# A change to a kernel

A Trainium2 kernel in Tile. Each change is traced through the code before it is run; then its result is given, and at the end why.

## The inputs

From the reference program:

~~~python
D_MODEL = 2048
BATCH = 1
SEQ = 256
DEPTH = 2
HEAD_DIM = 64
N_Q_HEADS = 16
N_KV_HEADS = 4
Q_PER_KV = N_Q_HEADS // N_KV_HEADS
ATTN_WIDTH = N_Q_HEADS * HEAD_DIM
KV_WIDTH = N_KV_HEADS * HEAD_DIM
WINDOW = 128
BLOCK = 128
ROPE_THETA = 10000.0
SGU_GROUPS = 8
SGU_GROUP_DIM = 128
SGU_WIDTH = SGU_GROUPS * SGU_GROUP_DIM
CHUNK = 128
N_BRANCHES = 2
D_FF = ((-(-8 * D_MODEL // 3) + 255) // 256) * 256
IN_WIDTH = ATTN_WIDTH + 2 * KV_WIDTH + 2 * SGU_WIDTH + N_BRANCHES * D_MODEL
EPS = 1e-6
kernel_name = "hybrid_gated_swa_sgu_block"
_drawn_inputs = setup_inputs
def setup_inputs(seed: int = 0) -> dict:
    key = jax.random.key(seed)
    ks = jax.random.split(key, 17)
    D = D_MODEL
    def nrm(k, shape, scale):
        return jax.random.normal(k, shape, jnp.float32) * scale
    return {
        "x": nrm(ks[0], (BATCH, SEQ, D), 1.0),
        "mix_norm": 1.0 + nrm(ks[1], (DEPTH, D), 0.02),
        "w_in": nrm(ks[2], (DEPTH, D, IN_WIDTH), D ** -0.5),
        "q_norm": 1.0 + nrm(ks[3], (DEPTH, HEAD_DIM), 0.02),
        "k_norm": 1.0 + nrm(ks[4], (DEPTH, HEAD_DIM), 0.02),
        "sinks": nrm(ks[5], (DEPTH, N_Q_HEADS), 0.5),
        "sgu_ln_g": 1.0 + nrm(ks[6], (DEPTH, SGU_WIDTH), 0.02),
        "sgu_ln_b": nrm(ks[7], (DEPTH, SGU_WIDTH), 0.02),
        "w_spatial": nrm(ks[8], (DEPTH, SGU_GROUPS, CHUNK, CHUNK), 0.5 * CHUNK ** -0.5),
        "b_spatial": 1.0 + nrm(ks[9], (DEPTH, SGU_GROUPS, CHUNK), 0.02),
        "w_attn_branch": nrm(ks[10], (DEPTH, ATTN_WIDTH, D), ATTN_WIDTH ** -0.5),
        "w_sgu_branch": nrm(ks[11], (DEPTH, SGU_WIDTH, D), SGU_WIDTH ** -0.5),
        "w_out": nrm(ks[12], (DEPTH, D, D), D ** -0.5),
        "ffn_norm": 1.0 + nrm(ks[13], (DEPTH, D), 0.02),
        "w_gate": nrm(ks[14], (DEPTH, D, D_FF), D ** -0.5),
        "w_up": nrm(ks[15], (DEPTH, D, D_FF), D ** -0.5),
        "w_down": nrm(ks[16], (DEPTH, D_FF, D), D_FF ** -0.5),
    }
def setup_inputs(seed=0):
    import zlib
    import numpy as np
    out = dict(_drawn_inputs(seed))
    spreads = {}
    factors = {'mix_norm': 4.044,
     'q_norm': 8.0,
     'k_norm': 8.0,
     'sinks': 197.044,
     'sgu_ln_g': 24.456,
     'sgu_ln_b': 24.146,
     'b_spatial': 5.525,
     'ffn_norm': 10.292}
    for name, (base, spread) in spreads.items():
        noise = np.random.default_rng([zlib.crc32(name.encode()), seed]).standard_normal(out[name].shape)
        drawn = base * np.exp(spread * noise) if base else spread * noise
        out[name] = __import__('jax').numpy.asarray(drawn.astype(out[name].dtype))
    for name, factor in factors.items():
        out[name] = (out[name] * factor).astype(out[name].dtype)
    return out
~~~

## The kernel

This version passes the check below. Parts that the changes do not touch are left out, as marked.

~~~python
from contextlib import ExitStack
import concourse.bass as bass
import concourse.tile as tile
from concourse import mybir
from concourse.masks import make_identity
from concourse._compat import with_exitstack
F32 = mybir.dt.float32
F32R = mybir.dt.float32r
AF = mybir.ActivationFunctionType
ALU = mybir.AluOpType
AX = mybir.AxisListType
P = 128
NT = 2
S = P * NT
D = 2048
DEPTH = 2
# ... lines 17 to 19 left out
QW = NQ * HD
KVW = NKV * HD
G = 8
SW = G * P
FF = 5632
CW = 512
# ... lines 26 to 40 stand in the diff
def hybrid_trunk(ctx: ExitStack, tc: tile.TileContext, x, mix_norm, w_in, q_norm, k_norm, sinks,
                 sgu_ln_g, sgu_ln_b, w_spatial, b_spatial, w_attn_branch, w_sgu_branch, w_out,
                 ffn_norm, w_gate, w_up, w_down, cosine, sine, out):
# ... lines 44 to 56 stand in the diff
    def nm(s):
        uid[0] += 1
        return f"{s}_{uid[0]}"
    def slot(shape, dt=F32, name="s"):
        return big.tile(shape, dt, tag="s4", name=nm(name))
    def temp(shape=(P, CW), name="t"):
# ... lines 63 to 116 stand in the diff
    stream = Stream()
    steps = []
# ... lines 119 to 126 stand in the diff
            with tc.issue_after(stream.last.ins):
                fn()
    xs = const.tile([P, NT, D], F32, name="xs")
    for c in range(NCH):
        for t in range(NT):
            nc.sync.dma_start(xs[:, t, c * CW:(c + 1) * CW],
                              x[0, t * P:(t + 1) * P, c * CW:(c + 1) * CW])
        stream.load(LOAD_BY[c])
# ... lines 135 to 141 left out
    nc.scalar.activation(table, warm[:, :1], AF.Copy)
    pw_ = ps_at.tile([P, P], F32, tag="at", name="pwarm")
    for i in range(N_WARM):
        nc.tensor.matmul(pw_, warm, warm, start=True, stop=True)
    pf = ps_at.tile([P, CW], F32, tag="at", name="pf")
    nc.tensor.transpose(pf[:, :16], first_rows, ident[:16, :16])
    first_cols = const.tile([P, 16], F32, name="first_cols")
    nc.vector.tensor_copy(first_cols, pf[:, :16])
    neg_half = const.tile([P, 24], F32, name="neg_half")
    nc.gpsimd.memset(neg_half, -0.5)
    def bcast(dst, row):
# ... lines 153 to 217 stand in the diff
            self.ss = [tiny(NCH, f"ss{t}", 2) for t in range(NT)]
            self.units = [None] * NCH
        def squares(self, c):
            for t in range(NT):
# ... lines 222 to 230 stand in the diff
                v = tiny(1, f"var{t}", 2)
                nc.vector.tensor_reduce(out=v, in_=self.ss[t], axis=AX.X, op=ALU.add)
                nc.vector.tensor_scalar(out=v, in0=v, scalar1=1.0 / D, scalar2=EPS, op0=ALU.mult, op1=ALU.add)
                r_ = tiny(1, f"rstd{t}", 2)
                rsqrt(r_, v, 1)
                rh = tiny(1, f"rhalf{t}", 2)
                nc.vector.tensor_scalar(out=rh, in0=r_, scalar1=0.5, scalar2=None, op0=ALU.mult)
                rr = tiny(1, f"rr{t}", 2)
                nc.vector.tensor_tensor(out=rr, in0=r_, in1=rh, op=ALU.mult)
                self.r.append(r_)
                self.rh.append(rh)
                self.rr.append(rr)
    norm = Norm(first_cols)
    norm.unit(0, True)
    stream.split(W_SPLIT)
    after(1, lambda: norm.unit(1, True))
    after(3, lambda: norm.unit(2, True))
    after(5, lambda: norm.unit(3, True))
    for c in range(NCH):
        after(3 + c, lambda c=c: norm.squares(c))
    after(7, lambda: norm.finish())
    mask = const.tile([P, S], F32, name="mask")
# ... lines 253 to 261 left out
    NB = DEPTH * D // P
    NV = 2 * NB + DEPTH * G
# ... lines 264 to 268 left out
    def mix_cols(l):
        return vcols[:, l * 16:(l + 1) * 16]
    def ffn_cols(l):
        return vcols[:, NB + l * 16:NB + (l + 1) * 16]
    def columns():
        pv = ps_tr.tile([P, CW], F32, tag="tr", name="pv")
        nc.tensor.transpose(pv[:, :NV], vrows, ident[:NV, :NV])
        nc.vector.tensor_copy(vcols, pv[:, :NV])
    after(11, columns)
    H2 = HD // 2
    class Layer:
        def __init__(self, l):
            self.l = l
            self.wr = [None] * 2
            self.gn = lay.tile([P, 2, HD], F32, tag="gn", name=f"gn{l}")
            bcast(self.gn[:, 0, :], q_norm[l])
# ... lines 285 to 292 stand in the diff
                self.wr[i] = wr_ = temp((P, 4, P), "wsraw")
                eng.dma_start(wr_, w_spatial[l, 4 * i:4 * i + 4].rearrange("g i j -> i g j"))
# ... lines 295 to 302 stand in the diff
        def tables(self):
            l, gn = self.l, self.gn
            self.nsnk = lay.tile([P, NQ], F32, tag="nsnk", name=f"nsnk{l}")
            nc.vector.tensor_scalar(out=self.nsnk, in0=self.snk, scalar1=-1.0, scalar2=None, op0=ALU.mult)
            nc.vector.tensor_scalar(out=gn[:, 0, :], in0=gn[:, 0, :], scalar1=HD ** -0.5, scalar2=None, op0=ALU.mult)
            self.rope = []
            for i in range(2):
                ca = lay.tile([P, NT, 2, H2], F32, tag=f"ca{i}", name=f"ca{l}_{i}")
                sa = lay.tile([P, NT, 2, H2], F32, tag=f"sa{i}", name=f"sa{l}_{i}")
                for t in range(NT):
                    for hf in range(2):
                        g_same = gn[:, i, hf * H2:(hf + 1) * H2]
                        g_other = gn[:, i, (1 - hf) * H2:(2 - hf) * H2]
                        nc.vector.tensor_tensor(out=ca[:, t, hf, :], in0=cs[:, t, :], in1=g_same, op=ALU.mult)
                        nc.vector.scalar_tensor_tensor(out=sa[:, t, hf, :], in0=sn[:, t, :],
                                                       scalar=-1.0 if hf == 0 else 1.0, in1=g_other,
# ... lines 319 to 325 stand in the diff
                    nc.tensor.transpose(pw[:, g, :], self.wr[b][:, g, :], ident)
                nc.vector.tensor_copy(self.wsT[:, 4 * b:4 * b + 4, :], pw)
    layer = [None] * DEPTH
# ... lines 329 to 339 stand in the diff
    class Attention:
        def __init__(self, pl):
            self.pl = pl
            self.qT = [None] * 2
            self.att = [None] * 2
            self.attT = [None] * 2
            self.live = {}
        def rotate(self, src, n, rope, outs):
            ca, sa = rope
            v3 = src.rearrange("p t (n d) -> p t n d", d=HD)
            sq = slot([P, NT, n, HD], name="sq")
            rq = tiny(NT * n, "rq")
            def norms():
                nc.scalar.activation(sq.rearrange("p t n d -> p t (n d)"), src, AF.Square)
                ssq = tiny(NT * n, "ssq")
                nc.vector.tensor_reduce(out=ssq, in_=sq.rearrange("p t n d -> p (t n) d"), axis=AX.X, op=ALU.add)
                nc.vector.tensor_scalar(out=ssq, in0=ssq, scalar1=1.0 / HD, scalar2=EPS, op0=ALU.mult, op1=ALU.add)
                rsqrt(rq, ssq, NT * n)
            def scaled():
                nc.vector.tensor_tensor(
                    out=v3, in0=v3, op=ALU.mult,
                    in1=rq.rearrange("p (t n) -> p t n", n=n).unsqueeze(3).to_broadcast([P, NT, n, HD]))
            def swapped():
                for hf in range(2):
                    nc.vector.tensor_tensor(
                        out=sq[:, :, :, hf * H2:(hf + 1) * H2], in0=v3[:, :, :, (1 - hf) * H2:(2 - hf) * H2],
                        in1=sa[:, :, hf, :].unsqueeze(2).to_broadcast([P, NT, n, H2]), op=ALU.mult)
            def straight():
                nc.vector.tensor_tensor(
                    out=v3, in0=v3, op=ALU.mult,
                    in1=ca.rearrange("p t a h -> p t (a h)").unsqueeze(2).to_broadcast([P, NT, n, HD]))
            def joined():
                for o in (outs or [v3]):
                    nc.vector.tensor_tensor(out=o, in0=v3, in1=sq, op=ALU.add)
            for i, step in enumerate((norms, scaled, swapped, straight, joined)):
                after(1 + i, step)
        def keys(self, kv):
            self.kv = kv
# ... lines 378 to 395 stand in the diff
            snk, nsnk = self.pl.snk, self.pl.nsnk
            pr = slot([P, 2, 2, S], name="pr")
            for j in range(2):
                pscore = ps_at.tile([P, 2, S], F32, tag="at", name=nm("psc"))
                for i in range(2):
                    pair = 2 * g + i
                    nc.tensor.matmul(pscore[:, i, :nk],
                                     self.qT[pair // 4][j * HD:(j + 1) * HD, pair % 4, t * P:(t + 1) * P],
                                     self.kT[j * HD:(j + 1) * HD, g, :nk], start=True, stop=True)
                nc.vector.tensor_tensor(out=pr[:, :, j, :nk], in0=pscore[:, :, :nk],
                                        in1=mk.unsqueeze(1).to_broadcast([P, 2, nk]), op=ALU.add)
# ... lines 407 to 410 left out
            nc.vector.scalar_tensor_tensor(out=nm_, in0=mx, scalar=-1.0, in1=nsnk[:, 4 * g:4 * g + 4],
                                           op0=ALU.mult, op1=ALU.min)
            es = tiny(4, "es")
            nc.vector.tensor_tensor(out=es, in0=nm_, in1=snk[:, 4 * g:4 * g + 4], op=ALU.add)
# ... lines 415 to 419 left out
            nc.vector.tensor_tensor(out=den, in0=den, in1=es, op=ALU.add)
            rd = tiny(4, "rd")
            nc.vector.reciprocal(out=rd, in_=den)
            after(5, lambda: self.weights(t, g, pr4, rd))
        def weights(self, t, g, pr4, rd):
            pT = []
            for kb in range(t + 1):
                pt = ps_tr.tile([P, 4, P], F32, tag="tr", name=nm("ppt"))
                for h in range(4):
                    nc.tensor.transpose(pt[:, h, :], pr4[:, h, kb * P:(kb + 1) * P], ident)
                pT_ = temp((P, 4, P), "pT")
                nc.scalar.activation(pT_, pt, AF.Copy)
                pT.append(pT_)
            after(3, lambda: self.values(t, g, pT, rd))
        def values(self, t, g, pT, rd):
            po = ps_at.tile([P, 4, HD], F32, tag="at", name=nm("po"))
            for h in range(4):
                for kb in range(t + 1):
                    nc.tensor.matmul(po[:, h, :], pT[kb][:, h, :],
                                     self.kv[:, kb, KVW + g * HD:KVW + (g + 1) * HD],
# ... lines 440 to 443 left out
    class Spatial:
        def __init__(self, pl, nrm):
            self.pl, self.nrm = pl, nrm
            self.vt, self.sguT = [None] * 2, [None] * 2
        def gelu(self, ps, dst, t):
# ... lines 449 to 455 left out
            nc.vector.scalar_tensor_tensor(out=dst[:, t, :], in0=sq, scalar=1.0, in1=xh,
                                           op0=ALU.add, op1=ALU.mult)
        def v(self, c, ps):
            self.vt[c] = vt = slot([P, NT, CW], name="v")
            for t in range(NT):
                after(1 + t, lambda t=t: self.gelu(ps, vt, t))
                after(4 + 3 * t, lambda t=t: self.center(c, t))
        def center(self, c, t):
# ... lines 464 to 471 left out
            nc.vector.tensor_scalar(out=ve, in0=mv2[:, :, 1], scalar1=EPS, scalar2=None, op0=ALU.add)
            rv = tiny(4, "rv")
            rsqrt(rv, ve, 4)
            for g in range(4):
                nc.vector.tensor_scalar(out=vt[:, t, g * P:(g + 1) * P], in0=vt[:, t, g * P:(g + 1) * P],
                                        scalar1=mv[:, 2 * g:2 * g + 1], scalar2=rv[:, g:g + 1],
                                        op0=ALU.subtract, op1=ALU.mult)
            sl = slice(c * CW, (c + 1) * CW)
            nc.vector.tensor_tensor(out=vt[:, t, :], in0=vt[:, t, :], in1=self.pl.lng[:, sl], op=ALU.mult)
            nc.vector.tensor_tensor(out=vt[:, t, :], in0=vt[:, t, :], in1=self.pl.lnb[:, sl], op=ALU.add)
        def u(self, c, ps):
            ut = slot([P, NT, CW], name="u")
            for t in range(NT):
                after(1 + t, lambda t=t: self.gelu(ps, ut, t))
            for b in range(2):
                after(12 + 3 * b, lambda b=b: self.mix(c, b, ut))
            after(20 + 16 * c, lambda: transposed(self.sguT, c, ut))
        def mix(self, c, b, ut):
            pg = ps_at.tile([P, 2, NT, P], F32, tag="at", name=nm("psg"))
            for i in range(2):
                g = 4 * c + 2 * b + i
                o = (2 * b + i) * P
                nc.tensor.matmul(pg[:, i], self.pl.wsT[:, g, :], self.vt[c][:, :, o:o + P], start=True, stop=True)
            for i in range(2):
                g = 4 * c + 2 * b + i
                o = (2 * b + i) * P
                u = ut[:, :, o:o + P]
# ... lines 499 to 590 stand in the diff
def kernel(**inputs):
    import numpy as _np
    import concourse.bacc as _bacc
    import concourse.tile as _tile
    from concourse import mybir as _mybir
# ... lines 596 to 598 left out
    def give(name, a):
        arrays[f"in_{name}_dram"] = a
        args.append(nc.dram_tensor(f"in_{name}_dram", a.shape, _mybir.dt.from_np(a.dtype), kind="ExternalInput").ap())
    for name in _INS:
        give(name, _np.ascontiguousarray(inputs[name]))
    pos = _np.arange(S, dtype=_np.float32)
# ... lines 605 to 608 left out
    for i, (shape, dtype) in enumerate(_OUTS):
        dt = _mybir.dt.from_np(_np.dtype(dtype))
        args.append(nc.dram_tensor(f"out_{i}_dram", shape, dt, kind="ExternalOutput").ap())
# ... lines 612 to 615 left out
~~~

## The check

Each version is built for the chip and then run in the instruction-level simulator with its race detector on. The run must end, and the outputs must be finite and agree with the reference within bounds. A version can fail by a data race, a semaphore race, a deadlock, NaN or inf, wrong values, a read of memory that it has not written, or a refusal by the build. The simulator fills memory that was never written with NaN and refuses most reads of bytes that still belong to an earlier tile. Tile gives a tile its slot at its first write; tiles of one tag take their slots in the order in which the code first writes them, while other ready work may be reordered; a deadlock over slots is found when the kernel is built.

## Change 1, to the kernel above

~~~diff
--- before.py
+++ after.py
@@ -26,15 +26,19 @@
 NCH = D // CW
 EPS = 1e-6
 B = 32
-W_LOAD = 5
-W_SPLIT = 3
+CW2 = 2 * CW
+W_LOAD = 4
+W_SPLIT = 5
 N_WARM = 8
-TT = 1
+N_BIG = 23
+G_WAIT = 8
 K_TURN = 7
 Q_TURN = 7
-Q_FIRST = 12
-Q_STEP = 5
-LOAD_BY = (1, 3, 4, 4)
+Q_FIRST = 19
+Q_STEP = 4
+LOAD_BY = (1, 1, 2, 2)
+ROUNDS = ((0, 1, 2, 3), (4, 5, 6, 7), (8, 9, 10))
+M_OUT, M_FFN, M_DOWN = 1, 1, 1
 GELU_A = 0.044715
 GELU_C = 0.7978845608028654
 @with_exitstack
@@ -44,13 +48,13 @@
     nc = tc.nc
     const = ctx.enter_context(tc.tile_pool(name="const", bufs=1))
     lay = ctx.enter_context(tc.tile_pool(name="lay", bufs=1))
-    big = ctx.enter_context(tc.tile_pool(name="big", bufs=29))
-    wraw = ctx.enter_context(tc.tile_pool(name="wraw", bufs=4))
-    wsp = ctx.enter_context(tc.tile_pool(name="wsp", bufs=3))
-    tmp = ctx.enter_context(tc.tile_pool(name="tmp", bufs=5))
-    turned = ctx.enter_context(tc.tile_pool(name="turned", bufs=TT))
+    big = ctx.enter_context(tc.tile_pool(name="big", bufs=N_BIG))
+    wraw = ctx.enter_context(tc.tile_pool(name="wraw", bufs=W_LOAD))
+    wsp = ctx.enter_context(tc.tile_pool(name="wsp", bufs=W_SPLIT))
+    tmp = ctx.enter_context(tc.tile_pool(name="tmp", bufs=4))
+    turned = ctx.enter_context(tc.tile_pool(name="turned", bufs=1))
     small = ctx.enter_context(tc.tile_pool(name="small", bufs=4))
-    ps_acc = ctx.enter_context(tc.tile_pool(name="ps_acc", bufs=4, space=bass.MemoryType.PSUM))
+    ps_acc = ctx.enter_context(tc.tile_pool(name="ps_acc", bufs=1, space=bass.MemoryType.PSUM))
     ps_tr = ctx.enter_context(tc.tile_pool(name="ps_tr", bufs=2, space=bass.MemoryType.PSUM))
     ps_at = ctx.enter_context(tc.tile_pool(name="ps_at", bufs=2, space=bass.MemoryType.PSUM))
     uid = [0]
@@ -63,54 +67,113 @@
         return tmp.tile(list(shape), F32, tag="t2", name=nm(name))
     def tiny(n, name, bufs=None):
         return small.tile([P, n], F32, tag=f"{name}{n}", name=nm(name), bufs=bufs)
-    def cols_of(w_ap, n):
-        return [w_ap[:, j * CW:(j + 1) * CW] for j in range(n)]
     O_KV, O_U, O_V, O_GATE = QW, QW + 2 * KVW, QW + 2 * KVW + SW, QW + 2 * KVW + 2 * SW
     NF = FF // CW
-    chunks = []
+    PRODUCTS = ("11", "t1", "t2", "22", "t3", "21", "t4")
+    class Job:
+        def __init__(self, cols, units=None, m=0):
+            self.cols = cols
+            self.wide = cols[0].shape[1] == CW2
+            self.pair = self.wide or len(cols) == 2
+            self.units = units if units is not None else list(range(cols[0].shape[0] // CW))
+            self.m = m
+            self.steps = []
+    jobs, loads, parts = [], [], []
+    def load_of(job, u, h=None):
+        ks = slice(u * CW, (u + 1) * CW) if h is None else slice(u * CW + h * 2 * P, u * CW + (h + 1) * 2 * P)
+        loads.append((job, [c[ks, :].rearrange("(k p) n -> p k n", p=P) for c in job.cols]))
+        return len(loads) - 1
+    def add_job(cols, units=None, m=0):
+        job = Job(cols, units, m)
+        jobs.append(job)
+        held = {}
+        for u in job.units[:m]:
+            held[u] = load_of(job, u, 0), load_of(job, u, 1)
+        for i, name in enumerate(PRODUCTS if m else ()):
+            for n, u in enumerate(job.units[:m]):
+                a, b = held[u]
+                v = {"11": (a, 0), "12": (a, 1), "21": (b, 0), "22": (b, 1)}
+                src, total = {"11": ("11", None), "22": ("22", None), "21": ("21", None),
+                              "t1": ("11", ("12", "11")), "t2": ("11", ("22", "11")),
+                              "t3": ("12", ("22", "12")), "t4": ("11", ("21", "11"))}[name]
+                parts.append((v[src], total and (v[total[0]], v[total[1]])))
+                job.steps.append((name, u, n == m - 1))
+        for u in job.units[m:]:
+            if not job.pair:
+                a = load_of(job, u)
+                for h in range(2):
+                    parts.append(((a, h), None))
+                    job.steps.append(("whole", u, (h, 0)))
+            else:
+                for h in range(2):
+                    a = load_of(job, u, h)
+                    for c in range(2):
+                        parts.append(((a, c), None))
+                        job.steps.append(("whole", u, (h, c)))
     for l in range(DEPTH):
         wl = w_in[l]
-        for o in (O_KV, 0, CW, O_V, O_V + CW, O_U, O_U + CW):
-            chunks.append(wl[:, o:o + CW])
-        chunks += cols_of(wl[:, O_GATE:O_GATE + D], NCH)
-        chunks += cols_of(w_attn_branch[l], NCH)
-        for j in range(NCH):
-            chunks.append(wl[:, O_GATE + D + j * CW:O_GATE + D + (j + 1) * CW])
-            chunks.append(w_sgu_branch[l, :, j * CW:(j + 1) * CW])
-        chunks += cols_of(w_out[l], NCH)
-        for f in range(NF):
-            chunks.append(w_gate[l, :, f * CW:(f + 1) * CW])
-            chunks.append(w_up[l, :, f * CW:(f + 1) * CW])
-        chunks += cols_of(w_down[l], NCH)
-    halves = [(w, h) for w in chunks for h in range(w.shape[0] // (2 * P))]
+        add_job([wl[:, O_KV:O_KV + CW]])
+        for o in (0, O_V, O_U, O_GATE, O_GATE + CW2):
+            add_job([wl[:, o:o + CW2]])
+        for o in (0, CW2):
+            add_job([w_attn_branch[l, :, o:o + CW2]])
+        for o in (0, CW2):
+            add_job([wl[:, O_GATE + D + o:O_GATE + D + o + CW2]])
+            add_job([w_sgu_branch[l, :, o:o + CW2]])
+        for o in (0, CW2):
+            add_job([w_out[l, :, o:o + CW2]], m=M_OUT)
+        for fs in ROUNDS:
+            for f in fs[::2]:
+                if f + 1 < NF:
+                    for w in (w_gate, w_up):
+                        add_job([w[l, :, f * CW:(f + 2) * CW]], m=M_FFN)
+                else:
+                    add_job([w[l, :, f * CW:(f + 1) * CW] for w in (w_gate, w_up)], m=M_FFN)
+            for o in (0, CW2):
+                add_job([w_down[l, :, o:o + CW2]], units=list(fs), m=M_DOWN)
     class Stream:
         def __init__(self):
             self.raws, self.parts = [], []
             self.at = 0
         def load(self, upto):
-            while len(self.raws) < min(upto, len(halves)):
-                w, h = halves[len(self.raws)]
-                raw = wraw.tile([P, 2, CW], F32, tag="raw", name=nm("raw"))
-                src = w[2 * h * P:2 * (h + 1) * P, :].rearrange("(k p) n -> p k n", p=P)
-                if self.raws:
-                    self.loaded = nc.sync.dma_start(raw, src)
+            while len(self.raws) < min(upto, len(loads)):
+                job, srcs = loads[len(self.raws)]
+                raw = wraw.tile([P, 2 * CW2], F32, tag="raw", name=nm("raw"))
+                if not job.pair:
+                    v = raw.rearrange("p (h k n) -> p h k n", h=2, n=CW)
+                    views = [v[:, h] for h in range(2)]
+                    for h in range(2):
+                        src = srcs[0][:, 2 * h:2 * h + 2]
+                        for k in range(2) if not self.raws else (None,):
+                            ks = slice(0, 2) if k is None else slice(k, k + 1)
+                            self.loaded = nc.sync.dma_start(views[h][:, ks], src[:, ks])
                 else:
-                    for i in range(2):
-                        self.loaded = nc.sync.dma_start(raw[:, i:i + 1], src[:, i:i + 1])
-                self.raws.append(raw)
+                    v = raw.rearrange("p (k c n) -> p k c n", c=2, n=CW)
+                    views = [v[:, :, c] for c in range(2)]
+                    if job.wide:
+                        self.loaded = nc.sync.dma_start(raw.rearrange("p (k n) -> p k n", n=CW2), srcs[0])
+                    else:
+                        for c in range(2):
+                            self.loaded = nc.sync.dma_start(views[c], srcs[c])
+                self.raws.append(views)
         def split(self, upto):
-            while len(self.parts) < min(upto, len(halves)):
-                raw = self.raws[len(self.parts)]
+            while len(self.parts) < min(upto, len(parts)):
+                (i, j), total = parts[len(self.parts)]
+                self.load(i + 1)
+                raw = self.raws[i][j]
+                if total is not None:
+                    (ia, ja), (ib, jb) = total
+                    nc.vector.tensor_tensor(out=raw, in0=self.raws[ia][ja], in1=self.raws[ib][jb], op=ALU.subtract)
                 hi = wsp.tile([P, 2, CW], F32R, tag="hi", name=nm("whi"))
                 lo = wsp.tile([P, 2, CW], F32R, tag="lo", name=nm("wlo"))
                 one = len(self.parts) < 2
-                for i in ([slice(0, 1), slice(1, 2)] if one else [slice(0, 2)]):
-                    nc.scalar.activation(hi[:, i, :], raw[:, i, :], AF.Copy)
-                    self.last = nc.vector.tensor_tensor(out=lo[:, i, :], in0=raw[:, i, :], in1=hi[:, i, :].bitcast(F32),
-                                            op=ALU.subtract)
+                for k in ([slice(0, 1), slice(1, 2)] if one else [slice(0, 2)]):
+                    nc.scalar.activation(hi[:, k, :], raw[:, k, :], AF.Copy)
+                    self.last = nc.vector.tensor_tensor(out=lo[:, k, :], in0=raw[:, k, :],
+                                                        in1=hi[:, k, :].bitcast(F32), op=ALU.subtract)
                 self.parts.append((hi, lo))
         def next(self):
-            self.load(self.at + W_LOAD)
+            self.load(parts[self.at][0][0] + W_LOAD)
             self.split(self.at + W_SPLIT)
             self.at += 1
             return self.parts[self.at - 1]
@@ -119,8 +182,8 @@
     slot_no = [0]
     def after(n, fn):
         steps.append((slot_no[0] + n, fn))
-    def tick():
-        slot_no[0] += 1
+    def tick(n=1):
+        slot_no[0] += n
         due = [s for s in steps if s[0] <= slot_no[0]]
         steps[:] = [s for s in steps if s[0] > slot_no[0]]
         for _, fn in sorted(due, key=lambda s: s[0]):
@@ -153,65 +216,157 @@
         nc.gpsimd.dma_start(dst, row.unsqueeze(0).to_broadcast([P, row.shape[0]]))
     def rsqrt(dst, src, n):
         nc.gpsimd.tensor_tensor(out=dst, in0=src, in1=neg_half[:, :n], op=ALU.pow)
-    def product(units):
-        ps = [ps_acc.tile([P, CW], F32, tag="acc", name=nm("acc")) for _ in range(NT)]
-        n = 2 * len(units)
-        for h in range(n):
+    banks = [0, 1, 2, 3]
+    job_no = [0]
+    def acc(b):
+        return ps_acc.tile([P, CW], F32, tag=f"acc{b}", name=nm("acc"))
+    def three(ps, a, b, hi, lo, first, last):
+        nc.tensor.matmul(ps, a, hi, start=first, stop=False, skip_group_check=True)
+        nc.tensor.matmul(ps, a, lo, start=False, stop=False, skip_group_check=True)
+        nc.tensor.matmul(ps, b, hi, start=False, stop=last, skip_group_check=True)
+    def run(units, done):
+        job = jobs[job_no[0]]
+        job_no[0] += 1
+        own = [acc(b) for b in (banks if job.pair else banks[:2])]
+        if job.m:
+            a, e, x, y = own
+            ps = [[x, y], [e, a]]
+            banks[:] = [banks[2], banks[3], banks[1], banks[0]]
+            into = {"11": a, "t1": e, "t2": a, "22": e, "t3": a, "21": x, "t4": y}
+            begun = {id(x), id(y)}
+            held = {}
+        elif job.pair:
+            ps = [own[:2], own[2:]]
+            begun = set()
+        else:
+            ps = [own]
+            banks[:] = banks[2:] + banks[:2]
+            begun = set()
+        left = [sum(1 for s in job.steps if s[0] == "whole" and s[2][1] == c) for c in range(len(ps))]
+        def kept(name, src):
+            held[name] = temp(name=name)
+            nc.scalar.activation(held[name], src, AF.Copy)
+        for n, (name, u, at) in enumerate(job.steps):
             hi, lo = stream.next()
-            uh, ul = units[h // 2]
+            unit = units[u]
+            if name != "whole":
+                p = into[name]
+                for k in range(2):
+                    ah, al = unit.block(name, k)
+                    three(p, ah, al, hi[:, k, :], lo[:, k, :], id(p) not in begun, at and k == 1)
+                    begun.add(id(p))
+                if at:
+                    with tc.high_priority():
+                        if name == "11":
+                            nc.scalar.activation(x, a, AF.Copy)
+                        elif name == "t1":
+                            kept("p5", e)
+                        elif name == "t2":
+                            kept("u2", a)
+                        elif name == "22":
+                            nc.vector.tensor_tensor(out=e, in0=e, in1=held["u2"], op=ALU.add)
+                        elif name == "t3":
+                            nc.scalar.activation(y, a, AF.Copy)
+                            nc.vector.tensor_tensor(out=a, in0=a, in1=held["p5"], op=ALU.add)
+                if n < len(job.steps) - 1:
+                    tick(0.5)
+                continue
+            h, c = at
+            left[c] -= 1
             for t in range(NT):
+                p = ps[c][t]
                 for kk in range(2):
-                    k = 2 * (h % 2) + kk
-                    a, b = uh[:, k, t * P:(t + 1) * P], ul[:, k, t * P:(t + 1) * P]
-                    first = h == 0 and kk == 0
-                    last = h == n - 1 and kk == 1
-                    nc.tensor.matmul(ps[t], a, hi[:, kk, :], start=first, stop=False)
-                    nc.tensor.matmul(ps[t], a, lo[:, kk, :], start=False, stop=False)
-                    nc.tensor.matmul(ps[t], b, hi[:, kk, :], start=False, stop=last)
-            if h < n - 1:
-                tick()
-        return ps
-    def turn(dst, src):
-        iv = src.rearrange("p t (k j c) -> p t k j c", j=4, c=B)
-        ov = dst.rearrange("p k (t i c) -> p t k i c", t=NT, c=B)
-        def blocks(j):
-            for i in range(4):
-                nc.vector.transpose(ov[j * B:(j + 1) * B, :, :, i, :], iv[i * B:(i + 1) * B, :, :, j, :])
-        blocks(0)
-        for j in range(1, 4):
-            after(j, lambda j=j: blocks(j))
-    def transposed(units, c, src, scale=None, cols=None, on_pe=False):
-        uh = slot([P, 4, S], F32R, "uh")
-        ul = slot([P, 4, S], F32R, "ul")
-        def parts(k0, n, src_t):
+                    k = 2 * h + kk
+                    three(p, unit.hi[:, k, t * P:(t + 1) * P], unit.lo[:, k, t * P:(t + 1) * P], hi[:, kk, :], lo[:, kk, :],
+                          id(p) not in begun, left[c] == 0 and kk == 1)
+                    begun.add(id(p))
+            if left[c] == 0:
+                done(c, ps[c])
+            tick()
+    class Unit:
+        def __init__(self, sums):
+            self.hi = slot([P, 4, S], F32R, "uh")
+            self.lo = slot([P, 4, S], F32R, "ul")
+            if sums:
+                self.shi = slot([P, 4, 2, P], F32R, "sh")
+                self.slo = slot([P, 4, 2, P], F32R, "sl")
+        def block(self, name, k):
+            if name in ("11", "21", "t4"):
+                kk, t = {"11": (k, 0), "21": (2 + k, 0), "t4": (2 + k, 1)}[name]
+                return tuple(w[:, kk, t * P:(t + 1) * P] for w in (self.hi, self.lo))
+            i = {"t1": 0, "t2": 1, "t3": 2, "22": 3}[name]
+            return self.shi[:, i, k, :], self.slo[:, i, k, :]
+    def flat(v):
+        return v.rearrange("p a b -> p (a b)") if len(v.shape) == 3 else v.rearrange("p a b c -> p (a b c)")
+    def gathered(dst, src):
+        blk = turned.tile([P, 4, 4, NT, B], F32, tag="blk", name=nm("blk"))
+        for t in range(NT):
+            nc.vector.transpose(blk[:, :, :, t, :].rearrange("p j k c -> p k j c"),
+                                src[:, t, :].rearrange("p (k j c) -> p k j c", j=4, c=B))
+        ov = dst.rearrange("p k (t i c) -> p i (k t) c", t=NT, c=B)
+        for i in range(4):
+            for j in range(4):
+                nc.gpsimd.dma_start(ov[j * B:(j + 1) * B, i],
+                                    blk[i * B:(i + 1) * B, j].rearrange("p k t c -> p (k t) c"))
+    def transposed(units, c, src, scale=None, cols=None, on_pe=False, sums=False):
+        unit = Unit(sums)
+        def scaled(k):
+            return (scale or 1.0) if cols is None else cols[:, k:k + 1]
+        def plain(k0, n, src_t):
             step = n if cols is None else 1
             for k in range(0, n, step):
-                g = (scale or 1.0) if cols is None else cols[:, k0 + k:k0 + k + 1]
-                nc.scalar.activation(uh[:, k0 + k:k0 + k + step, :], src_t[:, k:k + step, :], AF.Copy, scale=g)
+                nc.scalar.activation(unit.hi[:, k0 + k:k0 + k + step, :], src_t[:, k:k + step, :], AF.Copy,
+                                     scale=scaled(k0 + k))
             for k in range(0, n, step):
-                g = (scale or 1.0) if cols is None else cols[:, k0 + k:k0 + k + 1]
                 kk = slice(k0 + k, k0 + k + step)
                 nc.vector.scalar_tensor_tensor(
-                    out=ul[:, kk, :].rearrange("p k s -> p (k s)"),
-                    in0=src_t[:, k:k + step, :].rearrange("p k s -> p (k s)"), scalar=g,
-                    in1=uh[:, kk, :].bitcast(F32).rearrange("p k s -> p (k s)"), op0=ALU.mult, op1=ALU.subtract)
+                    out=flat(unit.lo[:, kk, :]), in0=flat(src_t[:, k:k + step, :]), scalar=scaled(k0 + k),
+                    in1=flat(unit.hi[:, kk, :].bitcast(F32)), op0=ALU.mult, op1=ALU.subtract)
+        def two(hi, lo, full):
+            nc.scalar.activation(hi, full, AF.Copy)
+            nc.vector.tensor_tensor(out=flat(lo), in0=flat(full), in1=flat(hi.bitcast(F32)), op=ALU.subtract)
+        def combined(f):
+            s4 = slot([P, 4, 2, P], name="sums")
+            a11, a12, a21, a22 = (f[:, 2 * h:2 * h + 2, t * P:(t + 1) * P] for t in range(2) for h in range(2))
+            for i, (p, q, op) in enumerate(((a21, a22, ALU.add), (s4[:, 0], a11, ALU.subtract),
+                                            (a11, a21, ALU.subtract), (a12, s4[:, 1], ALU.subtract))):
+                nc.vector.tensor_tensor(out=s4[:, i], in0=p, in1=q, op=op)
+            two(unit.hi, unit.lo, f)
+            two(unit.shi, unit.slo, s4)
+            units[c] = unit
         if on_pe:
+            f = turned.tile([P, 4, S], F32, tag="tt", name=nm("tt")) if sums else None
             for b in range(2):
                 pt = ps_tr.tile([P, 2, S], F32, tag="tr", name=nm("pt"))
                 for kk in range(2):
                     k = 2 * b + kk
                     for t in range(NT):
                         nc.tensor.transpose(pt[:, kk, t * P:(t + 1) * P], src[:, t, k * P:(k + 1) * P], ident)
-                parts(2 * b, 2, pt)
-            units[c] = (uh, ul)
+                if sums:
+                    step = 2 if cols is None else 1
+                    for k in range(0, 2, step):
+                        nc.scalar.activation(f[:, 2 * b + k:2 * b + k + step, :], pt[:, k:k + step, :], AF.Copy,
+                                             scale=scaled(2 * b + k))
+                else:
+                    plain(2 * b, 2, pt)
+            if sums:
+                combined(f)
+            units[c] = unit
             return
         tt = turned.tile([P, 4, S], F32, tag="tt", name=nm("tt"))
         def done():
-            parts(2, 2, tt[:, 2:4])
-            units[c] = (uh, ul)
-        turn(tt, src)
-        after(4, lambda: parts(0, 2, tt))
-        after(5, done)
+            if sums:
+                if cols is not None or scale is not None:
+                    for k in range(4) if cols is not None else (None,):
+                        kk = slice(0, 4) if k is None else slice(k, k + 1)
+                        nc.scalar.activation(tt[:, kk], tt[:, kk], AF.Copy, scale=scaled(k))
+                combined(tt)
+            else:
+                plain(0, 2, tt[:, 0:2])
+                plain(2, 2, tt[:, 2:4])
+            units[c] = unit
+        gathered(tt, src)
+        after(G_WAIT, done)
     class Norm:
         def __init__(self, cols):
             self.cols = cols
@@ -222,9 +377,9 @@
                 junk = temp(name="junk")
                 nc.scalar.activation(junk, xs[:, t, c * CW:(c + 1) * CW], AF.Square,
                                      accum_out=self.ss[t][:, c:c + 1])
-        def unit(self, c, on_pe=False):
+        def unit(self, c, on_pe=False, sums=False):
             transposed(self.units, c, xs[:, :, c * CW:(c + 1) * CW], cols=self.cols[:, 4 * c:4 * c + 4],
-                       on_pe=on_pe)
+                       on_pe=on_pe, sums=sums)
         def finish(self):
             self.r, self.rh, self.rr = [], [], []
             for t in range(NT):
@@ -285,8 +440,6 @@
             bcast(self.gn[:, 1, :], k_norm[l])
             self.snk = lay.tile([P, NQ], F32, tag="snk", name=f"snk{l}")
             bcast(self.snk, sinks[l])
-            self.lng = lay.tile([P, SW], F32, tag="lng", name=f"lng{l}")
-            self.lnb = lay.tile([P, SW], F32, tag="lnb", name=f"lnb{l}")
         def fetch(self, i, eng):
             l = self.l
             if i < 2:
@@ -295,8 +448,13 @@
                 nc.gpsimd.affine_select(wr_, wr_, pattern=[[0, 4], [-1, P]], base=0, channel_multiplier=1,
                                         compare_op=ALU.is_ge, fill=0.0)
             else:
-                dst, row = ((self.lng, sgu_ln_g), (self.lnb, sgu_ln_b))[i - 2]
+                dst = slot([P, SW], name="ln")
+                row = (sgu_ln_g, sgu_ln_b)[i - 2]
                 eng.dma_start(dst, row[l].unsqueeze(0).to_broadcast([P, SW]))
+                if i == 2:
+                    self.lng = dst
+                else:
+                    self.lnb = dst
         def fetch_behind(self, i):
             with tc.issue_after(stream.loaded.ins):
                 self.fetch(i, nc.sync)
@@ -319,7 +477,7 @@
                                                        op0=ALU.mult, op1=ALU.mult)
                 self.rope.append((ca, sa))
         def spatial(self):
-            self.wsT = lay.tile([P, G, P], F32, tag="wsT", name=f"wsT{self.l}")
+            self.wsT = slot([P, G, P], name="wsT")
             for b in range(2):
                 pw = ps_tr.tile([P, 4, P], F32, tag="tr", name=nm("pw"))
                 for g in range(4):
@@ -329,11 +487,7 @@
     def prepare(l):
         layer[l] = pl = Layer(l)
         after(6, pl.tables)
-        if l:
-            for i in range(4):
-                pl.fetch(i, nc.gpsimd)
-            after(13, pl.spatial)
-            return
+    def parameters(pl):
         for n, i in ((13, 2), (17, 3), (21, 0), (25, 1)):
             after(n, lambda i=i: pl.fetch_behind(i))
         after(34, pl.spatial)
@@ -378,18 +532,18 @@
             kd = slot([P, NT, NKV, 2, HD], name="kd")
             self.rotate(kv[:, :, :KVW], NKV, self.pl.rope[1], [kd[:, :, :, j, :] for j in range(2)])
             self.kT = slot([P, NKV, S], name="kT")
-            after(K_TURN, lambda: turn(self.kT, kd.rearrange("p t n a d -> p t (n a d)")))
+            after(K_TURN, lambda: gathered(self.kT, kd.rearrange("p t n a d -> p t (n a d)")))
         def queries(self, c, q):
             self.rotate(q, NQ // 2, self.pl.rope[0], None)
             self.qT[c] = slot([P, 4, S], name="qT")
             self.att[c] = slot([P, NT, CW], name="att")
-            after(Q_TURN, lambda: turn(self.qT[c], q))
-            n = Q_FIRST + (4 * Q_STEP - 8) * c
+            after(Q_TURN, lambda: gathered(self.qT[c], q))
+            n = Q_FIRST + 4 * Q_STEP * c
             for t in range(NT):
                 for g in (2 * c, 2 * c + 1):
                     after(n, lambda t=t, g=g: self.scores(t, g))
                     n += Q_STEP
-            after(n + 6, lambda: transposed(self.attT, c, self.att[c]))
+            after(n + 6, lambda: transposed(self.attT, c, self.att[c], on_pe=c == 1))
         def scores(self, t, g):
             nk = P * (t + 1)
             mk = mask[:, P:] if t == 0 else mask
@@ -499,92 +653,104 @@
                 bc = 2 * NB + G * self.pl.l + g
                 nc.vector.scalar_tensor_tensor(out=u, in0=pg[:, i], scalar=vcols[:, bc:bc + 1], in1=u,
                                                op0=ALU.add, op1=ALU.mult)
-    def gate(units):
-        ps = product(units)
-        dst = slot([P, NT, CW], name="gate")
-        for t in range(NT):
-            nc.scalar.activation(dst[:, t, :], ps[t], AF.Tanh, scale=norm.rh[t])
-        tick()
-        return dst
-    def residual(units, cols):
-        nxt = Norm(cols) if cols is not None else None
-        for j in range(NCH):
-            ps = product(units)
-            for t in range(NT):
-                n = 1 if cols is not None or j < NCH - 1 else 2
-                w = CW // n
-                for i in range(n):
-                    sl = slice(j * CW + i * w, j * CW + (i + 1) * w)
-                    nc.vector.tensor_tensor(out=xs[:, t, sl], in0=ps[t][:, i * w:(i + 1) * w], in1=xs[:, t, sl],
-                                            op=ALU.add)
-                    if cols is None:
-                        eng = nc.sync if i == 0 else nc.scalar
-                        eng.dma_start(out[0, t * P:(t + 1) * P, sl], xs[:, t, sl])
-            if cols is not None:
-                after(2, lambda j=j: nxt.unit(j, j == NCH - 1))
-                after(3, lambda j=j: nxt.squares(j))
-                if j == NCH - 1:
-                    after(4, lambda: nxt.finish())
-            tick()
-        return nxt
+    def residual(units, nxt, sums, out_at=None):
+        for j in range(0, NCH, 2):
+            def done(c, ps, j=j):
+                o = j + c
+                for t in range(NT):
+                    n = 2 if out_at is not None and o == NCH - 1 else 1
+                    w = CW // n
+                    for i in range(n):
+                        sl = slice(o * CW + i * w, o * CW + (i + 1) * w)
+                        nc.vector.tensor_tensor(out=xs[:, t, sl], in0=ps[t][:, i * w:(i + 1) * w], in1=xs[:, t, sl],
+                                                op=ALU.add)
+                        if out_at is not None:
+                            eng = nc.sync if i == 0 else nc.scalar
+                            eng.dma_start(out_at[0, t * P:(t + 1) * P, sl], xs[:, t, sl])
+                if nxt is not None:
+                    after(2, lambda: nxt.unit(o, on_pe=j == 2, sums=sums and o == 0))
+                    after(3, lambda: nxt.squares(o))
+                    if o == NCH - 1:
+                        after(4, lambda: nxt.finish())
+            run(units, done)
     prepare(0)
     for l in range(DEPTH):
+        pl = layer[l]
+        parameters(pl)
         kv = slot([P, NT, CW], name="kv")
         qs = [slot([P, NT, CW], name="q") for _ in range(2)]
-        att = spa = None
-        for dst in [kv] + qs:
-            ps = product(norm.units)
-            if att is None:
-                att, spa = Attention(layer[l]), Spatial(layer[l], norm)
+        att, spa = Attention(pl), Spatial(pl, norm)
+        def scaled_into(dst, ps):
             for t in range(NT):
                 nc.vector.tensor_scalar(out=dst[:, t, :], in0=ps[t], scalar1=norm.r[t], scalar2=None, op0=ALU.mult)
-            if dst is kv:
-                att.keys(kv)
+        def kv_done(c, ps):
+            scaled_into(kv, ps)
+            att.keys(kv)
+        def q_done(c, ps):
+            scaled_into(qs[c], ps)
+            att.queries(c, qs[c])
+        run(norm.units, kv_done)
+        run(norm.units, q_done)
+        run(norm.units, spa.v)
+        run(norm.units, spa.u)
+        ga, gb, mT = [None] * NCH, [None] * NCH, [None] * NCH
+        def gate(dst, j):
+            def done(c, ps):
+                dst[j + c] = slot([P, NT, CW], name="gate")
+                for t in range(NT):
+                    nc.scalar.activation(dst[j + c][:, t, :], ps[t], AF.Tanh, scale=norm.rh[t])
+            run(norm.units, done)
+        def branch(dst, j, units, then=None):
+            def done(c, ps):
+                d = dst[j + c]
+                for t in range(NT):
+                    nc.vector.scalar_tensor_tensor(out=d[:, t, :], in0=d[:, t, :], scalar=1.0, in1=ps[t],
+                                                   op0=ALU.add, op1=ALU.mult)
+                    if then is not None:
+                        then(j + c, t)
+                if then is not None:
+                    after(2, lambda: transposed(mT, j + c, ga[j + c], scale=0.5, on_pe=j == 2,
+                                                sums=M_OUT and j + c == 0))
+            run(units, done)
+        def merge(j, t):
+            nc.vector.tensor_tensor(out=ga[j][:, t, :], in0=ga[j][:, t, :], in1=gb[j][:, t, :], op=ALU.add)
+        for j in (0, 2):
+            gate(ga, j)
+        for j in (0, 2):
+            branch(ga, j, att.attT)
+        for j in (0, 2):
+            gate(gb, j)
+            branch(gb, j, spa.sguT, merge)
+        norm = Norm(ffn_cols(l))
+        residual(mT, norm, M_FFN)
+        nxt = Norm(mix_cols(l + 1)) if l + 1 < DEPTH else None
+        for i, fs in enumerate(ROUNDS):
+            hid, hT = {}, {}
+            def gate_done(f, ps):
+                hid[f] = a = slot([P, NT, CW], name="hid")
+                for t in range(NT):
+                    th = a[:, t, :]
+                    nc.scalar.activation(th, ps[t], AF.Tanh, scale=norm.rh[t])
+                    nc.vector.scalar_tensor_tensor(out=th, in0=th, scalar=1.0, in1=ps[t], op0=ALU.add, op1=ALU.mult)
+            def up_done(f, ps):
+                a = hid[f]
+                for t in range(NT):
+                    nc.vector.scalar_tensor_tensor(out=a[:, t, :], in0=ps[t], scalar=norm.rr[t], in1=a[:, t, :],
+                                                   op0=ALU.mult, op1=ALU.mult)
+                after(2, lambda: transposed(hT, f, a, on_pe=f in fs[-2:], sums=f in fs[:M_DOWN]))
+            for f in fs[::2]:
+                if f + 1 < NF:
+                    run(norm.units, lambda c, ps: gate_done(f + c, ps))
+                    run(norm.units, lambda c, ps: up_done(f + c, ps))
+                else:
+                    run(norm.units, lambda c, ps: (gate_done, up_done)[c](f, ps))
+            if i == len(ROUNDS) - 1:
+                if nxt is not None:
+                    prepare(l + 1)
+                residual(hT, nxt, False, out if nxt is None else None)
             else:
-                att.queries(0 if dst is qs[0] else 1, dst)
-            tick()
-        for c in range(2):
-            spa.v(c, product(norm.units))
-            tick()
-        for c in range(2):
-            spa.u(c, product(norm.units))
-            tick()
-        ga = [gate(norm.units) for _ in range(NCH)]
-        for j in range(NCH):
-            ps = product(att.attT)
-            for t in range(NT):
-                nc.vector.scalar_tensor_tensor(out=ga[j][:, t, :], in0=ga[j][:, t, :], scalar=1.0, in1=ps[t],
-                                               op0=ALU.add, op1=ALU.mult)
-            tick()
-        mT = [None] * NCH
-        for j in range(NCH):
-            gb = gate(norm.units)
-            ps = product(spa.sguT)
-            for t in range(NT):
-                nc.vector.scalar_tensor_tensor(out=gb[:, t, :], in0=gb[:, t, :], scalar=1.0, in1=ps[t],
-                                               op0=ALU.add, op1=ALU.mult)
-                nc.vector.tensor_tensor(out=ga[j][:, t, :], in0=ga[j][:, t, :], in1=gb[:, t, :], op=ALU.add)
-            after(2, lambda j=j: transposed(mT, j, ga[j], scale=0.5, on_pe=j == NCH - 1))
-            tick()
-        norm = residual(mT, ffn_cols(l))
-        if l + 1 < DEPTH:
-            after(20, lambda: prepare(l + 1))
-        hT = [None] * NF
-        for f in range(NF):
-            ps = product(norm.units)
-            a = slot([P, NT, CW], name="hid")
-            for t in range(NT):
-                th = a[:, t, :]
-                nc.scalar.activation(th, ps[t], AF.Tanh, scale=norm.rh[t])
-                nc.vector.scalar_tensor_tensor(out=th, in0=th, scalar=1.0, in1=ps[t], op0=ALU.add, op1=ALU.mult)
-            tick()
-            ps = product(norm.units)
-            for t in range(NT):
-                nc.vector.scalar_tensor_tensor(out=a[:, t, :], in0=ps[t], scalar=norm.rr[t], in1=a[:, t, :],
-                                               op0=ALU.mult, op1=ALU.mult)
-            after(2, lambda f=f, a=a: transposed(hT, f, a))
-            tick()
-        norm = residual(hT, mix_cols(l + 1) if l + 1 < DEPTH else None)
+                residual(hT, None, False)
+        norm = nxt
 _INS = ['x', 'mix_norm', 'w_in', 'q_norm', 'k_norm', 'sinks', 'sgu_ln_g', 'sgu_ln_b', 'w_spatial', 'b_spatial',
         'w_attn_branch', 'w_sgu_branch', 'w_out', 'ffn_norm', 'w_gate', 'w_up', 'w_down']
 _OUTS = [((1, S, D), 'float32')]
~~~

### Trace

1. The diff, in order.
   - Constants: CW2 = 1024, W_LOAD 4, W_SPLIT 5, N_BIG 23, G_WAIT 8, ROUNDS.
   - Pools: `big` 29→23, `tmp` 5→4, `wsp` 3→5. `raw` doubles. `ps_acc` has four tags of one bank each.
   - Jobs, loads and parts replace chunks. Weight combinations are formed in place in `raw`.
   - `tick` takes 0.5.
   - `run` replaces `product`, with a seven-product form using banks a, e, x, y and temps p5, u2.
   - `gathered` replaces `turn` (tag `blk`, 16 gpsimd DMAs). `transposed` gains `sums` slots.
   - `lng`, `lnb` and `wsT` move from `lay` to tag `s4`.
   - `parameters` runs for both layers. The feed-forward runs in three rounds.

2. Space, changed pools per partition. Before: 118784 + 16384 + 24576 + 10240 + 4096, plus `lng`/`lnb`/`wsT` 12288, gives 186368. After: 23·4096 = 94208, raw 4·8192 = 32768, hi and lo 5·8192 = 40960, tmp 8192, tt and blk 8192, total 184320. It shrinks by 2048. PSUM: 4 + 2 + 2 = 8 banks.

3. Is the seven-product algebra right? `combined` gives S1 = a21+a22, S2 = S1−a11, S3 = a11−a21, S4 = a12−S2. The parts in order give B11; T1 = B12−B11 written over 11; T2 = B22−T1 over 11; B22; T3 = B22−B12 over 12; B21; and B21−T2 over 11. B12 is read by t1 before t3 overwrites it, and B22 is never overwritten. Bank a holds P1, then P1+P6, then +P7, then +p5, which is C22. Bank e holds P5+P3+u2 = C12. Bank x is P1+P2 = C11. Bank y is U3 + A22(B21−T2) = C21. `ps = [[x, y], [e, a]]` is indexed [c][t], which matches. `block` uses kk=k,t=0 for "11", kk=2+k,t=0 for "21", kk=2+k,t=1 for "t4". The signs and indices agree.

4. Is accumulation onto engine-written x and y sound? `begun = {id(x), id(y)}`, so their matmuls never carry start, and the seed is a nonzero ScalarE copy. The Trainium skill (PSUM) says ScalarE writes leave the has_written bits alone and that a non-start matmul adds where they are set. It warns that a clear bit would overwrite the seed. Each `acc{b}` tag has one bank. Before the first seven-product job (`w_out`), the wide jobs wrote all 512 columns of all four banks on 128 partitions, so every bit is set. No start goes to x or y afterwards, and starts on a and e clear only their own banks. The DVE adds to e and a keep the bits too, so the later "whole" products add. Each DVE add has one PSUM input and a 4-byte output.

5. Weight buffers. Could loading a+4 wait on raw a before its last reader is written? At "22" the source is b = a+1, so `self.load(b + 4)` reaches a+4. One step earlier `split(at + 5)` with at = 2 had already written parts 0..6, t4 included. Is b loaded when t2 is first split? That happens at relative position −2, source a−1, loading through a+2. Yes. The parts alive are at..at+4, five against five `hi` and `lo` slots, and the matmuls of at−1 are already written.

6. Job order against `run` order: kv, q, v, u; gates 0, 2; attention branch 0, 2; then gate and sgu branch alternating; `w_out`; per round gate/up pairs, f = 10 as a two-column pair, then down. It is the same in both. The narrow kv load views `h k n` cover rows 2h and 2h+1; the wide view `k c n` cuts columns at 512.

7. Timing of units, layer 0. kv occupies slots 0–7; units 1, 2, 3 come due at 1, 3, 5 and are used at 2, 4, 6. `finish` at 7 precedes `kv_done` at 7, and `tables` at 6 precedes the rope read. q is done at 22 and 23, v at 38 and 39, u at 54 and 55. Scores start at 41 after `qT` is written at 29 and 30. `attT` 0 comes at 71, `attT` 1 at 80, used at 88. `sguT` comes at 82 and 99, used at 120. Last values of group c=0 come at 61, its transpose at 63; for c=1, 78 and 80.
   Feed-forward jobs last 3.5 + 12 = 15.5 ticks. A gathered unit needs 2 + 8. The shortest gap is the last down job, 3.5 + 8 = 11.5: norm unit 1 is due one tick after that job starts plus 8, so it exists. In the last round hT[8] has the f = 10 job to finish in; hT[9] and hT[10] are on PE and follow unit 8's 3.5 ticks. `fs` and `hT` are late-bound in the lambda, but it runs before the next round rebinds them.

8. Slots of `s4`, counted at the written points.
   - Slot 23: norm 8, kv, kT, lng, lnb, two q, two sq = 16.
   - Around 46: norm 8, kv, kT, lng, lnb, wsT, qT 2, v 2, att, pr 2 = 20.
   - 99: norm 8, attT 4, sguT 4, ga 4 = 20.
   - 143: norm 2, sguT 4, ga 2, mT 6, gb 2 = 16.
   - Feed-forward: norm 10, hT up to 10, one hid during a PE turn, at most 21.
   All fit in 23, so no first write needs a release by later-written code.

9. Tag `tt` has one slot. Units 0 and 1 gather one tick apart, while unit 0's `done` is written 8 ticks after its own gather. Does the second gather, earlier in code, close a cycle? Its DMAs wait for `done(0)`, which needs the first gather, s4 slots and `stream.last`; none of these needs the second gather. Other ready work may pass the blocked DMAs, so the first `done` proceeds. `blk` 1 waits only on gather 0's DMAs. No cycle appears; the cost is a stall.

10. Is the gather right? DVE transposes independent 32×32 blocks (the Trainium skill, VectorE), so blk[32i+r, j, k, t, c] = src[32i+c, t, 128k+32j+r]. The DMA moves it to dst[32j+r, k, 128t+32i+c], a transpose. (k t) merges because 256 = 2·128. Sixteen (i, j) DMAs cover all of dst.

11. Temps: p5 and u2 take two of four; `wsraw` holds two from 21 and 25 until 34, before any gelu. `lng` and `lnb` are written at 13 and 17 and read from 42; `wsT` is written at 34 and read at 66. The gelu temps are left out. In the feed-forward phase xs is read by units and squares before the down rounds add to it.

12. Weighing: no place led to a failure. The riskiest access is the non-start matmul onto the ScalarE copies in x and y, closed by the full-bank matmuls that set those bits earlier. Next is `tt` held across G_WAIT, which resolves as a stall. Treatment of a start-less group rests on `skip_group_check=True`, whose check is not printed. The forecast is a pass.

Verdict before the run: it passes the check (chance of passing: 77 in 100).

### Result

The version passed the check. It also gave the right result on a Trainium2 chip.

## Why change 1 passed

A near version deadlocked:

~~~text
DeadlockException: Deadlock detected!
Tile tt_605_3343 (needed by I-3347, InstDMACopy from kernel.py::309) is waiting for a slot of tag 'tt' of pool 'turned' (bufs=1); all of that tag's slots are held by tt_594_3299.
Tile s4_624_3482 (needed by I-3483, InstTensorTensor from kernel.py::332) is waiting for a slot of tag 'blk' of pool 'turned' (bufs=1); all of that tag's slots are held by blk_606_3344.
Tile acc_647_3637 (needed by I-3647, InstMatmult from kernel.py::224) is waiting for a slot of tag 'acc2' of pool 'ps_acc' (bufs=1); all of that tag's slots are held by acc_596_3319.
[cut]
~~~

From that version to this one:

~~~diff
--- before.py
+++ after.py
@@ -300,12 +300,13 @@
         return v.rearrange("p a b -> p (a b)") if len(v.shape) == 3 else v.rearrange("p a b c -> p (a b c)")
     def gathered(dst, src):
-        blk = turned.tile([P, NT, CW], F32, tag="blk", name=nm("blk"))
+        blk = turned.tile([P, 4, 4, NT, B], F32, tag="blk", name=nm("blk"))
         for t in range(NT):
-            nc.vector.transpose(blk[:, t, :], src[:, t, :])
-        iv = blk.rearrange("p t (k j c) -> p j k t c", j=4, c=B)
-        ov = dst.rearrange("p k (t i c) -> p i k t c", t=NT, c=B)
+            nc.vector.transpose(blk[:, :, :, t, :].rearrange("p j k c -> p k j c"),
+                                src[:, t, :].rearrange("p (k j c) -> p k j c", j=4, c=B))
+        ov = dst.rearrange("p k (t i c) -> p i (k t) c", t=NT, c=B)
         for i in range(4):
             for j in range(4):
-                nc.gpsimd.dma_start(ov[j * B:(j + 1) * B, i], iv[i * B:(i + 1) * B, j])
+                nc.gpsimd.dma_start(ov[j * B:(j + 1) * B, i],
+                                    blk[i * B:(i + 1) * B, j].rearrange("p k t c -> p (k t) c"))
     def transposed(units, c, src, scale=None, cols=None, on_pe=False, sums=False):
         unit = Unit(sums)
@@ -326,5 +327,5 @@
             nc.vector.tensor_tensor(out=flat(lo), in0=flat(full), in1=flat(hi.bitcast(F32)), op=ALU.subtract)
         def combined(f):
-            s4 = turned.tile([P, 4, 2, P], F32, tag="blk", name=nm("s4"))
+            s4 = slot([P, 4, 2, P], name="sums")
             a11, a12, a21, a22 = (f[:, 2 * h:2 * h + 2, t * P:(t + 1) * P] for t in range(2) for h in range(2))
             for i, (p, q, op) in enumerate(((a21, a22, ALU.add), (s4[:, 0], a11, ALU.subtract),
~~~

The place that could most easily have broken is two overlapping transposes. `gathered(tt, src)` for units 0 and 1 comes one tick apart, while `after(G_WAIT, done)` puts unit 0's `done` 8 ticks after its own gather. Tags `tt` and `blk` each have one slot.

Unit 1's DMAs therefore cannot first write their `tt` until `combined(tt)` of unit 0 has read the old one. Unit 1's `blk` stays held until those DMAs have read it.

In the near version `combined` took its scratch from that same tag: `s4 = turned.tile([P, 4, 2, P], F32, tag="blk", ...)`. The message prints the cycle: tt_605, needed by an InstDMACopy, waits for tt_594; s4_624, needed by an InstTensorTensor, waits for blk_606. Likely tt_594 belongs to the unit with sums and tt_605 and blk_606 to the next one. The wait of acc_647 is likely a consequence.

Here the line is `s4 = slot([P, 4, 2, P], name="sums")`, a 4096-byte tile of `big` with 23 slots. Unit 0 can finish, `tt` is released, and unit 1's DMAs go on.

The rule comes from the message and the code: a tile must not wait on a slot whose release needs the very instruction that is waiting to write that tile. The deadlock was found at build, so nothing of the near version reached a chip.

The trace in hindsight. Step 9 decided it: `done(0)` "needs the first gather, s4 slots and `stream.last`; none of these needs the second gather". That is the edge that closed the cycle in the near version, though the step did not single out the `sums` tile.

Step 8 is false in at least two counts. The first is "Slot 23: ... two q, two sq = 16". The second query block is done at 23 and its `norms` is due at 24, so slot 23 holds 15. The second is "Around 46: ... att, pr 2 = 20": `att` gets its slot at its first write in `values`, at 41 + 5 + 3 = 49, and `lng` and `lnb` are last read at 46, so the count there is 19. Nothing turns on either, since both are below 23.

Step 11 left the gelu temps open, and step 12 rested on `skip_group_check=True` for a check not printed. The build and simulator pass settle both for this kernel; the right chip result supports step 4's seeded banks.

To carry over. When transposes that share single-slot tags overlap, list for each waiting tile which instruction releases its slot and every slot that instruction still needs; a scratch tile sharing the tag of the next transpose's staging buffer can close a cycle.
